# A change to a kernel

A Trainium2 kernel in raw Bass. Each change is traced through the code before it is run; then its result is given, and at the end why.

## The inputs

From the reference program:

~~~python
D_MODEL = 1024
BATCH = 1
SEQ = 256
DEPTH = 2
CHUNK = 64
RET_HEADS = 4
RET_DK = 128
RET_DV = 256
CA_HEADS = 8
CA_DH = 64
CA_LEFT_CHUNKS = 8
REL_CLIP = 256
DA_HEADS = 4
DA_DH = 64
Q_BLOCK = 128
FFN_HIDDEN = -(-8 * D_MODEL // (3 * 256)) * 256
ROPE_THETA = 10000.0
LN_EPS = 1e-5
NEG_INF = -1e30
DEEPNORM_ALPHA = (2.0 * DEPTH) ** 0.25
DEEPNORM_BETA = (8.0 * DEPTH) ** -0.25
N_BRANCHES = 3
RET_QK_W = RET_HEADS * RET_DK
RET_V_W = RET_HEADS * RET_DV
CA_W = CA_HEADS * CA_DH
DA_QK_W = 2 * DA_HEADS * DA_DH
DA_V_W = DA_HEADS * 2 * DA_DH
IN_WIDTHS = (RET_QK_W, RET_QK_W, RET_V_W, RET_V_W, CA_W, CA_W, CA_W, DA_QK_W, DA_QK_W, DA_V_W, N_BRANCHES * D_MODEL)
IN_IS_VALUE = (False, False, True, False, False, False, True, False, False, True, False)
IN_TOTAL = sum(IN_WIDTHS)
PLE_DIM = 256
D_FF = 2752
M_HEADS = 4
M_HEAD_DIM = 256
M_WIDTH = M_HEADS * M_HEAD_DIM
M_CHUNK = 64
CONV_K = 4
A_Q_HEADS = 16
A_KV_HEADS = 4
A_HEAD_DIM = 64
WINDOW = 128
EPS = 1e-6
def setup_inputs(seed=0):
    out = dict(first_inputs(seed))
    for name, value in second_inputs(seed + 1).items():
        if name != "x":
            out[name + "_2"] = value
    return out
def setup_inputs(seed=0):
    import zlib
    import numpy as np
    out = dict(_drawn_inputs(seed))
    spreads = {}
    factors = {'ret_norm_g': 8.0,
     'ca_rel_bias': 8.0,
     'da_lambda_q1': 8.0,
     'da_lambda_k1': 2.721,
     'da_lambda_q2': 7.694,
     'da_lambda_k2': 7.15,
     'da_norm_g': 8.0,
     'w_branch_b': 4.731,
     'b_merge': 8.0,
     'ffn1_norm_2': 3.943,
     'mix_norm_2': 3.29,
     'm_conv_b_2': 54.379,
     'm_igate_b_2': 200.0,
     'm_out_norm_2': 5.442,
     'a_q_norm_2': 8.0,
     'a_k_norm_2': 8.0,
     'a_sinks_2': 27.095,
     'ffn2_norm_2': 4.027,
     'ple_norm_2': 36.626}
    for name, (base, spread) in spreads.items():
        noise = np.random.default_rng([zlib.crc32(name.encode()), seed]).standard_normal(out[name].shape)
        drawn = base * np.exp(spread * noise) if base else spread * noise
        out[name] = __import__('jax').numpy.asarray(drawn.astype(out[name].dtype))
    for name, factor in factors.items():
        out[name] = (out[name] * factor).astype(out[name].dtype)
    return out
~~~

## The kernel

This version passes the check below. Parts that the changes do not touch are left out, as marked.

~~~python
import math
from contextlib import ExitStack
import concourse.bass as bass
import numpy as np
from concourse import mybir
F32 = mybir.dt.float32
F32R = mybir.dt.float32r
I32 = mybir.dt.int32
ALU = mybir.AluOpType
ACT = mybir.ActivationFunctionType
AXX = mybir.AxisListType.X
P = 128
S = 256
R = S // P
D = 1024
KT = D // P
DEPTH = 2
CHUNK = 64
NEG = -1e30
UNIT = 1024
NRAW = 6
NS = 4
RH, RDK, RDV = 4, 128, 256
CH, CDH = 8, 64
GH = 8
DH, DDH = 4, 64
F1 = 2816
ALPHA = (2.0 * DEPTH) ** 0.25
LN_EPS = 1e-5
ROPE_THETA = 10000.0
F2 = 2752
EPS = 1e-6
MH, MDH = 4, 256
CONV_K = 4
AH, AKV, ADH = 16, 4, 64
WINDOW = 128
PLE = 256
class Step:
    def __init__(self, after_o=None, after_t=None, b=None, c=None, dst=None, first=None, form=None,
                 g=None, gate=None, h=None, half=None, heads=None, i=None, j=None, kept=None,
                 kg=None, kind=None, kt0=None, last=None, last_chunks=None, lhs=None, m=None,
                 made=None, n=None, new=None, nk=None, nth=None, o=None, of=None, off=None,
                 old=None, pair=None, roped=None, rows=None, s=None, scale=None, slot=None,
                 src=None, t=None, table=None, tile=None, u=None, which=None, width=None):
        self.after_o = after_o
        self.after_t = after_t
        self.b = b
        self.c = c
        self.dst = dst
        self.first = first
        self.form = form
        self.g = g
        self.gate = gate
        self.h = h
        self.half = half
        self.heads = heads
        self.i = i
        self.j = j
        self.kept = kept
        self.kg = kg
        self.kind = kind
# ... lines 62 to 64 left out
        self.lhs = lhs
# ... lines 66 to 71 left out
        self.o = o
        self.of = of
        self.off = off
        self.old = old
        self.pair = pair
        self.roped = roped
        self.rows = rows
        self.s = s
        self.scale = scale
        self.slot = slot
        self.src = src
        self.t = t
        self.table = table
        self.tile = tile
        self.u = u
        self.which = which
        self.width = width
class Plan:
    def __init__(self):
        self.steps = []
        self.units = []
        self.t = self.s = self.o = self.rows = self.roped = self.probs = self.n_gate = 0
        self.d = [0, 0]
        self.cc = {}
    def add(self, kind, **kw):
        self.steps.append(Step(kind=kind, **kw))
        return self.steps[-1]
    def begin(self):
        kept, self.steps = self.steps, []
        return kept
    def weave(self, before, dense, side):
        n, done, put = sum(st.kind == "unit" for st in dense), 0, 0
        self.steps = before
        for st in dense:
            self.steps.append(st)
            if st.kind == "unit":
                done += 1
                upto = len(side) * done // n
                self.steps += side[put:upto]
                put = upto
    def count(self, name):
        self.cc[name] = self.cc.get(name, 0) + 1
        return self.cc[name]
    def next_t(self):
        self.t += 1
        return self.t - 1
    def next_s(self):
        self.s += 1
        return self.s - 1
    def next_o(self):
        self.o += 1
        return self.o - 1
    def unit(self, w, lhs, kt0, nk, n, pair, nth, first, last, after_t, form="rows"):
        u = len(self.units)
        self.units.append((w, kt0, nk, n))
        self.add("unit", u=u, lhs=lhs, kt0=kt0, nk=nk, n=n, pair=pair, nth=nth, first=first, last=last,
                 after_t=after_t, form=form)
        return u
    def next_d(self, pair):
        self.d[pair] += 1
        return self.d[pair] - 1
    def chunk(self, w, lhs, nkt, n, pair, after_t, form="rows"):
        nth = self.next_d(pair)
        per = UNIT // n
        groups = [(k, min(per, nkt - k)) for k in range(0, nkt, per)]
        for i, (k0, nk) in enumerate(groups):
            u = self.unit(w, lhs, k0, nk, n, pair, nth, i == 0, i == len(groups) - 1, after_t, form)
        return Step(u=u, pair=pair, nth=nth)
def plan_block1():
    p = Plan()
    def split_rows(src, dst, nkt, scale=1.0, rows=0, after_o=0):
        for r in range(R):
            for kg in range(0, nkt, 4):
                last = p.next_t()
                p.add("split", t=last, src=src, dst=dst, tile=r, kg=kg, scale=scale, rows=rows, after_o=after_o)
        return last
    def project(w, cols, name, to_pair):
        c = p.chunk((w, cols), "x", KT, cols[0][1] - cols[0][0], to_pair, t_x)
        return c
    t_x = split_rows("x", "x", KT)
    p.add("lambda")
    q = {}
    for i, (name, c0, buf, off) in enumerate([
            ("rq", 0, "rq", 0), ("rk", 512, "rk", 0), ("rv0", 1024, "rv", 0), ("rv1", 1536, "rv", 512)]):
        c = p.chunk(("w_in", [(c0, c0 + 512)]), "x", KT, 512, i % 2, t_x)
        q[name] = p.add("keep", c=c, dst=buf, off=off)
        if name in ("rq", "rk"):
            q[name + "_rope"] = p.add("rope", of=q[name], src=buf, heads=RH, half=RDK // 2, table="ret", n=p.count("roped"))
    for j in range(2):
        c = p.chunk(("w_in", [(2048 + 512 * j, 2560 + 512 * j)]), "x", KT, 512, j, t_x)
        p.add("ret_gate", c=c, j=j)
    before = p.begin()
    for base, names in ((3072, ("cq", "ck", "cv")), (4608, ("dq", "dk", "dv"))):
        for i, name in enumerate(names):
            c = p.chunk(("w_in", [(base + 512 * i, base + 512 * i + 512)]), "x", KT, 512, len(q) % 2, t_x)
            q[name] = p.add("keep", c=c, dst=name, off=0)
            if name in ("dq", "dk"):
                q[name + "_rope"] = p.add("rope", of=q[name], src=name, heads=GH, half=DDH // 2, table="da",
                                          n=p.count("roped"))
    dense = p.begin()
    for src in ("rq", "rk"):
        for r in range(R):
            t_r = p.next_t()
            p.add("turn", t=t_r, src=src, dst="qT" if src == "rq" else "kT", tile=r, roped=q[src + "_rope"].n, kept=None)
    for i in range(RH + 1):
        if i < RH:
            q["ret_s", i] = p.add("ret_s", h=i, s=p.next_s(), after_t=t_r)
        if i >= 1:
            p.add("ret_pv", h=i - 1, s=q["ret_s", i - 1].s, o=p.next_o(), kept=(q["rv0"], q["rv1"]))
    p.add("ret_fin", rows=p.count("rows"))
    t_a = split_rows("rg", "oa", KT, rows=p.cc["rows"])
    p.weave(before, dense, p.begin())
    def gate(b, j, pair):
        c0 = 6144 + b * D + 512 * j
        c = p.chunk(("w_in", [(c0, c0 + 512)]), "x", KT, 512, pair, t_x)
        p.add("gate", c=c, b=b, j=j, n=p.count("gates"))
    def merge(b, j, w, lhs, nkt, t_l, pair):
        c = p.chunk((w, [(512 * j, 512 * j + 512)]), lhs, nkt, 512, pair, t_l)
        p.add("merge", c=c, b=b, j=j, n=2 * b + j + 1, rows=p.count("rows") if b == 2 and j == 1 else None)
    before = p.begin()
    for j in range(2):
        gate(0, j, j)
    for j in range(2):
        merge(0, j, "w_branch_a", "oa", KT, t_a, j)
    for b in (1, 2):
        for j in range(2):
            gate(b, j, j)
    dense = p.begin()
    for src in ("cq", "ck"):
        for r in range(R):
            t_c = p.next_t()
            p.add("turn", t=t_c, src=src, dst="qT" if src == "cq" else "kT", tile=r, roped=None, kept=q[src])
    tt = {}
    for i in range(CH + 2):
        if i < CH:
            p.add("ca_s", h=i, s=p.next_s(), after_t=t_c)
        if 1 <= i <= CH:
            tt[i - 1] = p.next_t()
            p.add("probs_T", h=i - 1, t=tt[i - 1], of="ca", n=i, slot=(i - 1) % 4)
        if i >= 2:
            h = i - 2
            if h % 4 == 0:
                o = p.next_o()
            p.add("ca_pv", h=h, o=o, t=tt[h], kept=q["cv"])
            if h % 4 == 3:
                p.add("ca_out", h=h, o=o)
    t_b = split_rows("cq", "ob", 4, after_o=o + 1)
    for src in ("dq", "dk"):
        for r in range(R):
            t_d = p.next_t()
            p.add("turn", t=t_d, src=src, dst="qT" if src == "dq" else "kT", tile=r, roped=q[src + "_rope"].n, kept=None)
    for i in range(DH + 2):
        if i < DH:
            for m in range(2):
                p.add("da_s", g=2 * i + m, s=p.next_s(), after_t=t_d)
            p.add("da_mix", h=i, n=p.count("mixed"))
        if 1 <= i <= DH:
            tt[i - 1] = p.next_t()
            p.add("probs_T", h=i - 1, t=tt[i - 1], of="da", n=i, slot=(2 * (i - 1)) % 4)
        if i >= 2:
            p.add("da_pv", h=i - 2, o=p.next_o(), t=tt[i - 2], kept=q["dv"])
    p.add("da_fin", rows=p.count("rows"))
    t_c2 = split_rows("dq", "oc", 4, rows=p.cc["rows"])
    p.weave(before, dense, p.begin())
    for b, w, lhs, t_l in ((1, "w_branch_b", "ob", t_b), (2, "w_branch_c", "oc", t_c2)):
        for j in range(2):
            merge(b, j, w, lhs, 4, t_l, j)
    t_m = split_rows("merged", "x", KT, scale=0.5, rows=p.cc["rows"])
    for j in range(2):
        c = p.chunk(("w_out", [(512 * j, 512 * j + 512)]), "x", KT, 512, j, t_m)
        p.add("resid", c=c, n=j, old=ALPHA, new=1.0)
    p.add("norm", which=0, rows=p.count("rows"))
    t_x2 = split_rows("x", "x", KT, rows=p.cc["rows"])
    plan_ffn(p, "w_ffn_in", "w_ffn_in", "w_ffn_out", F1, F1, t_x2, old=ALPHA, new=1.0)
    p.add("norm", which=1, rows=p.count("rows"))
    return p
def plan_ffn(p, w_gate, w_up, w_down, width, up_at, t_x, old=1.0, new=0.5):
    nch = -(-width // 256)
    turned = None
    for c in range(nch + 1):
        if c < nch:
            w = min(256, width - 256 * c)
            if w_gate == w_up:
                sel = (w_gate, [(256 * c, 256 * c + w), (up_at + 256 * c, up_at + 256 * c + w)])
            else:
                sel = ((w_gate, w_up), [(256 * c, 256 * c + w)])
            ch = p.chunk(sel, "x", KT, 2 * w, c % 2, t_x)
            p.add("swiglu", c=ch, i=c, width=w)
            made = ch
        if c >= 1:
            pw = min(256, width - 256 * (c - 1))
            turned = p.next_t()
            p.add("split_act", t=turned, i=c - 1, width=pw, made=before)
        before = made
    kt = -(-width // P)
    nth = [p.next_d(0), p.next_d(1)]
# ... lines 268 to 275 left out
def plan_block2():
    p = Plan()
    def split_rows(src, dst, nkt, scale=1.0, rows=0, after_o=0):
        for r in range(R):
            for kg in range(0, nkt, 4):
                last = p.next_t()
                p.add("split", t=last, src=src, dst=dst, tile=r, kg=kg, scale=scale, rows=rows, after_o=after_o)
        return last
    def rms(which):
        p.add("rms", which=which, n=p.count("rms"), rows=p.count("rows"))
        return split_rows("merged", "x", KT, rows=p.cc["rows"])
    def ffn(name, which):
        plan_ffn(p, name + "_w_gate", name + "_w_up", name + "_w_down", F2, None, rms(which))
    p.add("p_split")
    ffn("ffn1", 0)
    t_x = rms(1)
    def kept_rows(name, c0, dst, off, pair):
        c = p.chunk(("w_in", [(c0, c0 + 512)]), "x", KT, 512, pair, t_x)
        q[name] = p.add("keep_kv" if name == "akv" else "keep", c=c, dst=dst, off=off)
    def convolved(i, pair):
        c = p.chunk(("w_in", [(256 * i, 256 * i + 256)]), "x", KT, 256, pair, t_x, form="features")
        p.add("conv", c=c, i=i)
        q["conv", i] = c
    q = {}
    c = p.chunk(("w_in", [(4096, 4104)]), "x", KT, 8, 0, t_x)
    p.add("m_log", c=c)
    for i, (name, c0, dst, off) in enumerate([("aq0", 4104, "aqk", 0), ("aq1", 4616, "aqk", 512),
                                              ("akv", 5128, "aqk", 1024)]):
        kept_rows(name, c0, dst, off, (i + 1) % 2)
    p.add("a_norm", kept=(q["aq0"], q["aq1"], q["akv"]))
    before = p.begin()
    for i in range(4):
        for k in range(2):
            convolved(2 * i + k, k)
            if i or k:
                p.add("conv_silu", i=2 * i + k - 1, c=q["conv", 2 * i + k - 1])
        if i < 2:
            kept_rows(f"mv{i}", 2048 + 512 * i, "mv", 512 * i, 0)
        else:
            c = p.chunk(("w_in", [(3072 + 512 * (i - 2), 3584 + 512 * (i - 2))]), "x", KT, 512, 0, t_x)
            p.add("m_gate", c=c, j=i - 2, which="gt_a")
    p.add("conv_silu", i=7, c=q["conv", 7])
    dense = p.begin()
    for r in range(R):
        for half in range(3):
            t_a = p.next_t()
            p.add("a_turn", t=t_a, tile=r, half=half)
    tt = {}
    def window_head(i):
        if i < AH:
            p.add("aa_s", h=i, s=p.next_s(), after_t=t_a)
        if 1 <= i <= AH:
            tt[i - 1] = p.next_t()
            p.add("probs_T", h=i - 1, t=tt[i - 1], of="aa", n=i, slot=(i - 1) % 4)
        if i >= 2:
            h = i - 2
            if h % 4 == 0:
                q["o"] = p.next_o()
            p.add("aa_pv", h=h, o=q["o"], t=tt[h], kept=q["akv"])
            if h % 4 == 3:
                p.add("aa_out", h=h, o=q["o"])
    for i in range(AH + 2):
        window_head(i)
    t_a2 = split_rows("aqk", "ha", KT, after_o=q["o"] + 1)
    p.weave(before, dense, p.begin())
    before = p.begin()
    gates2 = []
    for of, which, c0 in (("hm", "gt", 5640), ("ha", "gt_a", 6664)):
        for j in range(2):
            cg = p.chunk(("w_in", [(c0 + 512 * j, c0 + 512 * j + 512)]), "x", KT, 512, j, t_x)
            p.add("gate2", c=cg, of=of, which=which, j=j)
            gates2.append(cg)
    for j in range(2):
        cp = p.chunk(("w_branch_a", [(512 * j, 512 * j + 512)]), "ha", KT, 512, j, t_a2)
        p.add("merge2", c=cp, gate=gates2[2 + j], which="gt_a", j=j, first=True)
    dense = p.begin()
    for h in range(MH):
        p.add("m_arow", h=h, s=p.next_s())
    p.add("m_floor")
    for i in range(MH + 2):
        if i < MH:
            p.add("m_s", h=i, s=p.next_s())
        if 1 <= i <= MH:
            tt[i - 1] = p.next_t()
            p.add("probs_T", h=i - 1, t=tt[i - 1], of="m", n=MH + AH + i, slot=i - 1)
        if i >= 2:
            p.add("m_pv", h=i - 2, o=p.next_o(), t=tt[i - 2], kept=(q["mv0"], q["mv1"]))
    p.add("m_fin", rows=p.count("rows"))
    t_m = split_rows("mo", "hm", KT, rows=p.cc["rows"])
    p.weave(before, dense, p.begin())
    for j in range(2):
        cp = p.chunk(("w_branch_m", [(512 * j, 512 * j + 512)]), "hm", KT, 512, j, t_m)
        p.add("merge2", c=cp, gate=gates2[j], which="gt", j=j, first=False, rows=p.count("rows") if j == 1 else None)
    t_g = split_rows("merged", "x", KT, scale=0.5, rows=p.cc["rows"])
    for j in range(2):
        c = p.chunk(("w_out", [(512 * j, 512 * j + 512)]), "x", KT, 512, j, t_g)
        p.add("resid", c=c, n=j, old=1.0, new=1.0)
    ffn("ffn2", 2)
    t_p = rms(3)
    for j in range(2):
        cg = p.chunk(("ple_gate_w", [(512 * j, 512 * j + 512)]), "x", KT, 512, 0, t_p)
        p.add("gate2", c=cg, which="gt", j=j)
        nth = p.next_d(1)
        u = p.unit(("ple_proj_w", [(512 * j, 512 * j + 512)]), "p", 0, PLE // P, 512, 1, nth, True, True, None)
        p.add("ple", c=Step(u=u, pair=1, nth=nth), gate=cg, which="gt", j=j)
    return p
class Memory:
    def __init__(self, nc, base, end):
        self.nc, self.base, self.end = nc, base, end
    def at(self, name, offset, shape, dt=F32):
        offset = (offset + 63) // 64 * 64
        size = int(np.prod(shape[1:])) * 4
        assert self.base + offset + size <= self.end, (name, self.base + offset + size - self.end)
        return self.nc.alloc_sbuf_tensor_at(name, list(shape), dt, offset=self.base + offset), offset + size
def build(nc, plan1, plan2, a):
    plans = [plan1, plan2]
    with ExitStack() as ctx:
        def sem(name):
            return ctx.enter_context(nc.semaphore(name))
        psum = [ctx.enter_context(nc.psum_tensor(f"bank{i}", [P, 512], F32)) for i in range(8)]
        DB, TB, SB, OB = psum[0:4], psum[4:6], psum[6], psum[7]
# ... lines 397 to 410 left out
        rows = sem("rows")
        roped = sem("roped")
# ... lines 413 to 416 left out
        gates = sem("gates")
# ... lines 418 to 443 left out
        fence = nc.alloc_sbuf_tensor("fence", [P, 16], F32)
# ... lines 445 to 458 left out
        def buf(name, shape, dt=F32, at=None):
            nonlocal o
            if at is None:
                b[name], o = mem.at(name, o, shape, dt)
            else:
                b[name], end = mem.at(name, at, shape, dt)
                return end
# ... lines 466 to 470 left out
        c0 = o
# ... lines 472 to 552 left out
        LAMBDA_DOT, G_RET, G_DA, LAM_INIT = 384, 0, 256, 640
        def slot_counts(u_total):
            return [-(-(u_total - s) // NRAW) for s in range(NRAW)]
# ... lines 556 to 558 left out
        with nc.Block() as block:
            @block.sync
            def _(sp):
                sp.dma_start(x[:, :, :], a["x"].rearrange("(r p) d -> p r d", p=P)).then_inc(c_loaded, 16)
                for u in range(NRAW):
                    sp.dma_start(raw[:, u, :], a["weights"][u]).then_inc(w_loaded[u], 16)
            @block.scalar
            def _(act):
                act.dma_start(ident[:, :], a["ident"]).then_inc(c_loaded, 16)
                act.dma_start(b["decay"][:, :, :], a["decay"]).then_inc(c_loaded, 16)
                act.dma_start(b["rope"][:, :, :, :], a["rope"]).then_inc(c_loaded, 16)
                act.dma_start(b["dmask"][:, :], a["dmask"]).then_inc(c_loaded, 16)
                act.wait_ge(c_loaded, 80)
        for block_no, plan in enumerate(plans):
# ... lines 573 to 578 left out
            with nc.Fori(0, DEPTH) as layer:
                with nc.Block() as block:
                    @block.sync
                    def _(sp):
                        for u in range(NRAW, U + NRAW):
                            w = u - NRAW if u < U else NRAW * ((U - 1 - (u - U)) // NRAW) + (u - U)
                            slot = u % NRAW if u < U else u - U
                            sp.wait_ge(lo_done, w + 1)
                            at = unit_base[block_no] + layer * U + u
                            sp.dma_start(raw[:, slot, :],
                                         a["weights"][bass.ds(at, 1)].rearrange("o p n -> p (o n)"))\
                              .then_inc(w_loaded[slot], 16)
                    @block.gpsimd
                    def _(pool):
                        chain = [0]
                        def link(ins):
                            chain[0] += 1
                            ins.then_inc(pool_chain, 1)
                            pool.wait_ge(pool_chain, chain[0])
# ... lines 598 to 601 left out
                        for st in steps:
                            if st.kind == "rope":
                                c = st.of.c
                                if st.n > 1:
                                    pool.wait_ge(roped, st.n - 1)
                                for r in range(R):
                                    pool.wait_ge(d_done[2 * c.pair + r], c.nth + 1)
# ... lines 609 to 621 left out
                                    if r == R - 1:
                                        last.then_inc(roped, 1)
                                    else:
                                        link(last)
# ... lines 626 to 632 left out
                            elif st.kind == "a_norm":
                                for kept in st.kept:
                                    for r in range(R):
                                        pool.wait_ge(d_done[2 * kept.c.pair + r], kept.c.nth + 1)
                                for r in range(R):
                                    if r:
# ... lines 639 to 654 left out
                    def _(act):
                        chain = [0]
                        def link(ins):
                            chain[0] += 1
                            ins.then_inc(act_chain, 1)
                            act.wait_ge(act_chain, chain[0])
                        def split_high(u):
                            used = plan.units[u][2] * plan.units[u][3]
                            s = u % NRAW
                            act.wait_ge(w_loaded[s], 16 * (slot_base[block_no][s] + u // NRAW + 1) + layer * (16 * cnt[block_no][s]))
                            act.activation(wh[:, u % NS, 0:used], raw[:, s, 0:used], ACT.Copy).then_inc(hi_done, 1)
                        def row(name):
                            return a[name][bass.ds(layer, 1)].rearrange("o p n -> p (o n)")
                        def param_loads_1():
                            act.dma_start(b["vec"][:, :], row("vec")).then_inc(p_vec, 16)
                            act.dma_start(b["bias"][:, :, :].rearrange("p h n -> p (h n)"), row("bias")).then_inc(p_bias, 16)
                            act.dma_start(b["b_merge"][:, :], row("b_merge")).then_inc(p_gate, 16)
                            act.dma_start(b["ln"][:, :, :].rearrange("p h n -> p (h n)"), row("ln1")).then_inc(p_norm, 16)
# ... lines 673 to 683 left out
                        for st in steps:
# ... lines 685 to 728 left out
                            elif k in ("ca_s", "da_s"):
                                n = st.h if k == "ca_s" else st.g
                                act.wait_ge(maxed, n + 1 + (CH if k == "da_s" else 0))
                                for r in (1, 0):
                                    part = b["Pn"][:, n % 4, 0:256] if r else b["Pn"][:, n % 4, 256:384]
# ... lines 734 to 747 left out
                            elif k == "gate":
                                for r in range(R):
                                    act.wait_ge(d_done[2 * st.c.pair + r], st.c.nth + 1)
                                g = b["gt_c" if st.b == 2 else "gt"][:, st.j, :, :]
                                act.activation(g, g, ACT.Tanh, scale=0.5).then_inc(gates, 1)
                            elif k == "rms":
                                if st.which:
# ... lines 755 to 792 left out
                            elif k == "m_arow":
                                act.wait_ge(maxed, AH + st.h + 1)
                                for r in (1, 0):
                                    part = b["Pn"][:, st.h, 0:256] if r else b["Pn"][:, st.h, 256:384]
# ... lines 797 to 838 left out
                    def _(dve):
                        chain = [0]
                        def link(ins):
                            chain[0] += 1
                            ins.then_inc(dve_chain, 1)
                            dve.wait_ge(dve_chain, chain[0])
                        def split_low(u):
                            used = plan.units[u][2] * plan.units[u][3]
                            dve.wait_ge(hi_done, u + 1)
                            dve.tensor_tensor(wl[:, u % NS, 0:used], raw[:, u % NRAW, 0:used],
                                              wh[:, u % NS, 0:used].bitcast(F32), ALU.subtract).then_inc(lo_done, 1)
                        def rsqrt(n, x_in, scale, eps):
                            vv, yy, tt = v[:, 0:n], y[:, 0:n], tn[:, 0:n]
                            link(dve.tensor_scalar(vv, x_in, scale, eps, ALU.mult, ALU.add))
                            link(dve.tensor_scalar(yy.bitcast(I32), vv.bitcast(I32), 1, None, ALU.arith_shift_right))
                            link(dve.tensor_scalar(yy.bitcast(I32), yy.bitcast(I32), -1.0, float(0x5f3759df),
                                                   ALU.mult, ALU.add))
                            for _ in range(4):
                                link(dve.tensor_tensor(tt, yy, yy, ALU.mult))
                                link(dve.tensor_tensor(tt, tt, vv, ALU.mult))
                                link(dve.tensor_scalar(tt, tt, -0.5, 1.5, ALU.mult, ALU.add))
                                link(dve.tensor_tensor(yy, yy, tt, ALU.mult))
                            return yy
                        for u in range(NS):
                            split_low(u)
                        for st in steps:
# ... lines 865 to 942 left out
                            elif k == "da_mix":
                                dve.wait_ge(soft, CH + 2 * st.h + 2)
                                link(dve.reciprocal(rc[:, 0:4], sm[:, 4 * st.h:4 * st.h + 4]))
                                link(dve.tensor_scalar(c1[:, 0:2], rc[:, 2:4], lamv[:, 4:5], None, ALU.mult))
# ... lines 947 to 973 left out
                            elif k == "merge":
                                dve.wait_ge(unit_done, st.c.u + 1)
                                dve.wait_ge(gates, st.n)
                                for r in range(R):
                                    bank = 2 * st.c.pair + r
# ... lines 979 to 997 left out
                            elif k == "norm":
                                for bank in range(4):
                                    dve.wait_ge(d_done[bank], st.last_chunks[bank // 2] + 1)
                                dve.wait_ge(p_norm, 16 * (st.which + 1))
                                for r in range(R):
                                    for j in range(2):
# ... lines 1004 to 1015 left out
                            elif k == "rms":
                                dve.wait_ge(sumsq, 2 * st.n)
                                rs = rsqrt(R, ss2[:, 0:R], 1.0 / D, EPS)
                                slot, count = {0: (0, 1), 1: (1, 1), 2: (0, 3), 3: (1, 2)}[st.which]
                                dve.wait_ge(p_gain[slot], 16 * count)
                                for r in range(R):
                                    last = dve.scalar_tensor_tensor(b["merged"][:, r, :], x[:, r, :], rs[:, r:r + 1],
# ... lines 1023 to 1063 left out
                            elif k == "a_norm":
                                for r in range(R):
                                    dve.wait_ge(squared, r + 1)
                                    dve.tensor_reduce(ssq[:, 20 * r:20 * r + 20], b["sq"][:, :].rearrange(
                                        "p (h k) -> p h k", h=AH + AKV), AXX, ALU.add).then_inc(summed, 1)
                                dve.wait_ge(summed, R)
                                rs = rsqrt(40, ssq, 1.0 / ADH, EPS)
# ... lines 1071 to 1078 left out
                            elif k == "m_arow":
# ... lines 1080 to 1086 left out
                                dve.tensor_tensor_reduce(b["Pn"][:, h, 256:384], SB[:, 0:128], b["masks"][:, 0, 128:256], 1.0,
                                                         0.0, ALU.add, ALU.max, mx2[:, h:h + 1]).then_inc(s_done, 1)
                                dve.wait_ge(s_done, st.s + 1)
                                dve.tensor_scalar(nmx2[:, h:h + 5:4], mx2[:, h:h + 5:4], -1.0, None, ALU.mult).then_inc(maxed, 1)
                            elif k == "m_floor":
                                dve.wait_ge(maxed, AH + MH)
                                dve.tensor_tensor(fl, nb, nmx2[:, 0:8], ALU.add).then_inc(floored, 1)
                            elif k == "m_s":
                                dve.wait_ge(s_ready, st.s + 1)
                                dve.wait_ge(soft, AH + st.h + 1)
                                h = st.h
                                for r in (1, 0):
# ... lines 1099 to 1119 left out
                            elif k == "aa_s":
# ... lines 1121 to 1127 left out
                                dve.tensor_tensor_reduce(b["Pn"][:, n % 4, 256:384], SB[:, 256:384], b["masks"][:, 1, 128:256],
                                                         ADH ** -0.5, sink, ALU.add, ALU.max, mx2[:, n:n + 1]).then_inc(s_done, 1)
                                dve.wait_ge(s_done, st.s + 1)
                                ins = dve.tensor_scalar(nmx2[:, n:n + 17:16], mx2[:, n:n + 17:16], -1.0, None, ALU.mult)
# ... lines 1132 to 1151 left out
                            elif k in ("merge2", "ple"):
                                dve.wait_ge(unit_done, st.c.u + 1)
                                for r in range(R):
                                    dve.wait_ge(d_done[2 * st.gate.pair + r], st.gate.nth + 1)
                                for r in range(R):
                                    bank = 2 * st.c.pair + r
# ... lines 1158 to 1180 left out
                    def _(pe):
                        def turned(t):
                            pe.wait_ge(t_done[t % 2], t // 2 + 1)
                            if t:
                                pe.wait_ge(t_done[(t - 1) % 2], (t - 1) // 2 + 1)
                        for st in steps:
# ... lines 1187 to 1220 left out
                            elif k in ("split", "split_act", "turn", "a_turn", "probs_T"):
# ... lines 1222 to 1224 left out
                                if k == "split":
                                    if st.rows:
                                        pe.wait_ge(rows, st.rows)
                                    if st.after_o:
                                        pe.wait_ge(o_done, st.after_o)
                                    src = [b[st.src][:, st.tile, (st.kg + i) * P:(st.kg + i + 1) * P] for i in range(4)]
                                elif k == "split_act":
# ... lines 1232 to 1234 left out
                                elif k == "a_turn":
                                    pe.wait_ge(a_normed, st.tile + 1)
                                    if st.half == 2:
                                        src = [b["akd"][:, st.tile, i, :, :].rearrange("p a k -> p (a k)") for i in range(AKV)]
                                    else:
                                        src = [b["aqk"][:, st.tile, (4 * st.half + i) * P:(4 * st.half + i + 1) * P] for i in range(4)]
                                elif k == "turn":
                                    if st.roped:
                                        pe.wait_ge(roped, st.roped)
                                    else:
                                        for r in range(R):
                                            pe.wait_ge(d_done[2 * st.kept.c.pair + r], st.kept.c.nth + 1)
                                    src = [b[st.src][:, st.tile, i * P:(i + 1) * P] for i in range(4)]
                                else:
# ... lines 1249 to 1277 left out
                            elif k == "m_arow":
# ... lines 1279 to 1291 left out
                                pe.matmul(SB[:, P:S], lb[:, 1, h, :], tri[:, 0:P], start=False, stop=False)
                                pe.matmul(SB[:, P:S], ib[:, 1, h, :], ident[:, :], start=False, stop=True).then_inc(s_ready, 1)
                            elif k == "m_s":
                                if st.s:
# ... lines 1296 to 1302 left out
                            elif k == "m_pv":
# ... lines 1304 to 1306 left out
                                for kept in st.kept:
                                    for r in range(R):
                                        pe.wait_ge(d_done[2 * kept.c.pair + r], kept.c.nth + 1)
                                pt = b["PT"][:, st.h % 2, :]
                                vs = [b["mv"][:, r, st.h * MDH:(st.h + 1) * MDH] for r in range(R)]
                                pe.matmul(OB[:, 0:MDH], pt[:, 0:P], vs[0], start=True, stop=True)
                                pe.matmul(OB[:, MDH:512], pt[:, P:S], vs[0], start=True, stop=False)
                                pe.matmul(OB[:, MDH:512], pt[:, S:384], vs[1], start=False, stop=True).then_inc(o_ready, 1)
                            elif k == "aa_s":
                                if st.s:
# ... lines 1317 to 1320 left out
                                pe.matmul(SB[:, 0:256], qT[:, P:S], kT, start=True, stop=True)
                                pe.matmul(SB[:, 256:384], qT[:, 0:P], kT[:, 0:P], start=True, stop=True).then_inc(s_ready, 1)
                            elif k == "aa_pv":
                                turned(st.t)
# ... lines 1325 to 1327 left out
                                for r in range(R):
                                    pe.wait_ge(d_done[2 * st.kept.c.pair + r], st.kept.c.nth + 1)
                                pt = b["PT"][:, st.h % 2, :]
                                kv = st.h // 4
# ... lines 1332 to 1338 left out
                            elif k == "ret_pv":
# ... lines 1340 to 1342 left out
                                for kept in st.kept:
                                    for r in range(R):
                                        pe.wait_ge(d_done[2 * kept.c.pair + r], kept.c.nth + 1)
                                pr = b["Pn"][:, st.h % 4, :]
                                vs = [b["rv"][:, r, st.h * RDV:(st.h + 1) * RDV] for r in range(R)]
                                pe.matmul(OB[:, 0:RDV], pr[:, 0:P], vs[0], start=True, stop=True)
                                pe.matmul(OB[:, RDV:512], pr[:, P:S], vs[0], start=True, stop=False)
                                pe.matmul(OB[:, RDV:512], pr[:, S:384], vs[1], start=False, stop=True).then_inc(o_ready, 1)
                            elif k in ("ca_pv", "da_pv"):
                                turned(st.t)
# ... lines 1353 to 1355 left out
                                for r in range(R):
                                    pe.wait_ge(d_done[2 * st.kept.c.pair + r], st.kept.c.nth + 1)
                                pt = b["PT"][:, st.h % 2, :]
                                if k == "ca_pv":
# ... lines 1360 to 1372 left out
            def _(sp):
                last = 1 if plan2.steps else 0
                for s in range(NRAW):
                    sp.wait_ge(w_loaded[s], 16 * (slot_base[last][s] + DEPTH * cnt[last][s] + 1))
                sp.dma_start(a["out"].rearrange("(r p) d -> p r d", p=P), x[:, :, :]).then_inc(stored, 16)
                sp.wait_ge(stored, 16)
def constants():
# ... lines 1380 to 1388 left out
    rope = np.zeros((S, 2, 96), f)
# ... lines 1390 to 1394 left out
    m = np.zeros((P, S), f)
    m[:CHUNK, 192:] = NEG * DDH ** 0.5
    c["dmask"] = m
    i, j = np.arange(P)[:, None], np.arange(S)[None, :]
# ... lines 1399 to 1403 left out
def weight_stream(inputs, plans, suffixes):
    total = sum(DEPTH * len(p.units) for p in plans) + NRAW
    out = np.zeros((total, P, UNIT), np.float32)
    at = 0
    for plan, suffix in zip(plans, suffixes):
        for l in range(DEPTH):
            for (names, cols), kt0, nk, n in plan.units:
                names = (names,) if isinstance(names, str) else names
                mats = [inputs[name + suffix][l] for name in names]
                k0, k1 = kt0 * P, min((kt0 + nk) * P, mats[0].shape[0])
                part = np.concatenate([m[k0:k1, c0:c1] for m in mats for c0, c1 in cols], 1)
                full = np.zeros((nk * P, n), np.float32)
                full[:k1 - k0] = part
                out[at, :, :nk * n] = full.reshape(nk, P, n).transpose(1, 0, 2).reshape(P, nk * n)
                at += 1
    return out
def spread(*vectors):
    v = np.concatenate([np.asarray(x, np.float32).reshape(DEPTH, -1) for x in vectors], 1)
    return np.ascontiguousarray(np.broadcast_to(v[:, None, :], (DEPTH, P, v.shape[1])))
def finish_plan(p):
    n = m = g2 = 0
    seen_t = None
    last_chunks = [0, 0]
    o = 0
    for st in p.steps:
        if st.kind in ("split", "split_act"):
            n += 1
            st.n = n
        if st.kind == "resid":
            last_chunks[st.c.pair] = st.c.nth
        if st.kind == "unit":
            if st.after_t == seen_t or st.lhs == "p":
                st.after_t = None
            else:
                seen_t = st.after_t
        if st.kind == "swiglu":
            st.m = m
            m += 1
        if st.kind == "gate2":
            g2 += 1
            st.n = g2
        if st.kind in ("norm", "rms"):
            st.last_chunks = tuple(last_chunks)
        if st.o is not None:
            o = st.o
        if st.kind in ("ret_fin", "da_fin", "m_fin"):
            st.o = o
    return p
def kernel(**inputs):
# ... lines 1453 to 1481 left out
    a = {k[3:]: nc.dram_tensor(k, v.shape, F32, kind="ExternalInput").ap() for k, v in arrays.items()}
    a["out"] = nc.dram_tensor("out", (S, D), F32, kind="ExternalOutput").ap()
# ... lines 1484 to 1487 left out
~~~

## The check

Each version is built for the chip and then run in the instruction-level simulator with its race detector on. The run must end, and the outputs must be finite and agree with the reference within bounds. A version can fail by a data race, a semaphore race, a deadlock, NaN or inf, wrong values, a read of memory that it has not written, or a refusal by the build. The simulator fills memory that was never written with NaN and refuses most reads of bytes that still belong to an earlier tile. The race detector takes semaphore waits and drains, with what follows from them, as order. Queue order serves between TensorE's matmuls and transposes, except in the row-tile case below; on another engine it does not order a compute instruction's write after an earlier compute instruction's read, whatever the distance. It also counts as data races, when nothing orders them, two engines on one PSUM bank and 32-partition quadrant, reads included; two matmuls from different row tiles of one tiling mode into one bank and quadrant; and two Pool instructions in which different Q7 cores both read or both write the same 16 partitions, the cores being counted from each operand's start partition. A wait on an engine's compute instruction covers its earlier compute instructions. Most reads of SBUF or PSUM bytes last written under another tensor's name are refused, padding included.

## Change 1, to the kernel above

~~~diff
--- before.py
+++ after.py
@@ -20,6 +20,7 @@
 UNIT = 1024
 NRAW = 6
 NS = 4
+LAG = 2
 RH, RDK, RDV = 4, 128, 256
 CH, CDH = 8, 64
 GH = 8
@@ -103,12 +104,19 @@
         n, done, put = sum(st.kind == "unit" for st in dense), 0, 0
         self.steps = before
         for st in dense:
+            if st.kind == "unit":
+                while any(sd.t == st.after_t for sd in side[put:]):
+                    self.steps.append(side[put])
+                    put += 1
             self.steps.append(st)
             if st.kind == "unit":
                 done += 1
-                upto = len(side) * done // n
-                self.steps += side[put:upto]
+                upto = max(put, len(side) * done // n)
+                self.steps += [sd for sd in side[put:upto] ]
                 put = upto
+    def pause(self, n):
+        for _ in range(n):
+            self.add("pause")
     def count(self, name):
         self.cc[name] = self.cc.get(name, 0) + 1
         return self.cc[name]
@@ -151,24 +159,56 @@
     t_x = split_rows("x", "x", KT)
     p.add("lambda")
     q = {}
+    for i, name in enumerate(("cq", "ck", "cv")):
+        c = p.chunk(("w_in", [(3072 + 512 * i, 3584 + 512 * i)]), "x", KT, 512, i % 2, t_x)
+        q[name] = p.add("keep", c=c, dst=name, off=0)
+    before = p.begin()
     for i, (name, c0, buf, off) in enumerate([
             ("rq", 0, "rq", 0), ("rk", 512, "rk", 0), ("rv0", 1024, "rv", 0), ("rv1", 1536, "rv", 512)]):
-        c = p.chunk(("w_in", [(c0, c0 + 512)]), "x", KT, 512, i % 2, t_x)
+        c = p.chunk(("w_in", [(c0, c0 + 512)]), "x", KT, 512, (i + 1) % 2, t_x)
         q[name] = p.add("keep", c=c, dst=buf, off=off)
         if name in ("rq", "rk"):
             q[name + "_rope"] = p.add("rope", of=q[name], src=buf, heads=RH, half=RDK // 2, table="ret", n=p.count("roped"))
     for j in range(2):
-        c = p.chunk(("w_in", [(2048 + 512 * j, 2560 + 512 * j)]), "x", KT, 512, j, t_x)
+        c = p.chunk(("w_in", [(2048 + 512 * j, 2560 + 512 * j)]), "x", KT, 512, (j + 1) % 2, t_x)
         p.add("ret_gate", c=c, j=j)
-    before = p.begin()
-    for base, names in ((3072, ("cq", "ck", "cv")), (4608, ("dq", "dk", "dv"))):
-        for i, name in enumerate(names):
-            c = p.chunk(("w_in", [(base + 512 * i, base + 512 * i + 512)]), "x", KT, 512, len(q) % 2, t_x)
-            q[name] = p.add("keep", c=c, dst=name, off=0)
-            if name in ("dq", "dk"):
-                q[name + "_rope"] = p.add("rope", of=q[name], src=name, heads=GH, half=DDH // 2, table="da",
-                                          n=p.count("roped"))
-    dense = p.begin()
+    for i, name in enumerate(("dq", "dk", "dv")):
+        c = p.chunk(("w_in", [(4608 + 512 * i, 5120 + 512 * i)]), "x", KT, 512, (i + 1) % 2, t_x)
+        q[name] = p.add("keep", c=c, dst=name, off=0)
+        if name in ("dq", "dk"):
+            q[name + "_rope"] = p.add("rope", of=q[name], src=name, heads=GH, half=DDH // 2, table="da",
+                                      n=p.count("roped"))
+    def gate(b, j, pair):
+        c0 = 6144 + b * D + 512 * j
+        c = p.chunk(("w_in", [(c0, c0 + 512)]), "x", KT, 512, pair, t_x)
+        p.add("gate", c=c, b=b, j=j, n=p.count("gates"))
+    def merge(b, j, w, lhs, nkt, t_l, pair):
+        c = p.chunk((w, [(512 * j, 512 * j + 512)]), lhs, nkt, 512, pair, t_l)
+        p.add("merge", c=c, b=b, j=j, n=2 * b + j + 1, rows=p.count("rows") if b == 2 and j == 1 else None)
+    for j in range(2):
+        gate(0, j, j)
+    dense_a = p.begin()
+    for src in ("cq", "ck"):
+        for r in range(R):
+            t_c = p.next_t()
+            p.add("turn", t=t_c, src=src, dst="qT" if src == "cq" else "kT", tile=r, roped=None, kept=q[src])
+    tt = {}
+    for i in range(CH + LAG + 1):
+        if i < CH:
+            p.add("ca_s", h=i, s=p.next_s(), after_t=t_c)
+        if LAG <= i < CH + LAG:
+            h = i - LAG
+            tt[h] = p.next_t()
+            p.add("probs_T", h=h, t=tt[h], of="ca", n=h + 1, slot=h % 4)
+        if i > LAG:
+            h = i - LAG - 1
+            if h % 4 == 0:
+                o = p.next_o()
+            p.add("ca_pv", h=h, o=o, t=tt[h], kept=q["cv"])
+            if h % 4 == 3:
+                p.add("ca_out", h=h, o=o)
+    p.pause(2)
+    t_b = split_rows("cq", "ob", 4, after_o=o + 1)
     for src in ("rq", "rk"):
         for r in range(R):
             t_r = p.next_t()
@@ -179,43 +219,8 @@
         if i >= 1:
             p.add("ret_pv", h=i - 1, s=q["ret_s", i - 1].s, o=p.next_o(), kept=(q["rv0"], q["rv1"]))
     p.add("ret_fin", rows=p.count("rows"))
+    p.pause(5)
     t_a = split_rows("rg", "oa", KT, rows=p.cc["rows"])
-    p.weave(before, dense, p.begin())
-    def gate(b, j, pair):
-        c0 = 6144 + b * D + 512 * j
-        c = p.chunk(("w_in", [(c0, c0 + 512)]), "x", KT, 512, pair, t_x)
-        p.add("gate", c=c, b=b, j=j, n=p.count("gates"))
-    def merge(b, j, w, lhs, nkt, t_l, pair):
-        c = p.chunk((w, [(512 * j, 512 * j + 512)]), lhs, nkt, 512, pair, t_l)
-        p.add("merge", c=c, b=b, j=j, n=2 * b + j + 1, rows=p.count("rows") if b == 2 and j == 1 else None)
-    before = p.begin()
-    for j in range(2):
-        gate(0, j, j)
-    for j in range(2):
-        merge(0, j, "w_branch_a", "oa", KT, t_a, j)
-    for b in (1, 2):
-        for j in range(2):
-            gate(b, j, j)
-    dense = p.begin()
-    for src in ("cq", "ck"):
-        for r in range(R):
-            t_c = p.next_t()
-            p.add("turn", t=t_c, src=src, dst="qT" if src == "cq" else "kT", tile=r, roped=None, kept=q[src])
-    tt = {}
-    for i in range(CH + 2):
-        if i < CH:
-            p.add("ca_s", h=i, s=p.next_s(), after_t=t_c)
-        if 1 <= i <= CH:
-            tt[i - 1] = p.next_t()
-            p.add("probs_T", h=i - 1, t=tt[i - 1], of="ca", n=i, slot=(i - 1) % 4)
-        if i >= 2:
-            h = i - 2
-            if h % 4 == 0:
-                o = p.next_o()
-            p.add("ca_pv", h=h, o=o, t=tt[h], kept=q["cv"])
-            if h % 4 == 3:
-                p.add("ca_out", h=h, o=o)
-    t_b = split_rows("cq", "ob", 4, after_o=o + 1)
     for src in ("dq", "dk"):
         for r in range(R):
             t_d = p.next_t()
@@ -231,11 +236,19 @@
         if i >= 2:
             p.add("da_pv", h=i - 2, o=p.next_o(), t=tt[i - 2], kept=q["dv"])
     p.add("da_fin", rows=p.count("rows"))
+    p.pause(5)
     t_c2 = split_rows("dq", "oc", 4, rows=p.cc["rows"])
-    p.weave(before, dense, p.begin())
-    for b, w, lhs, t_l in ((1, "w_branch_b", "ob", t_b), (2, "w_branch_c", "oc", t_c2)):
+    side = p.begin()
+    for j in range(2):
+        merge(0, j, "w_branch_a", "oa", KT, t_a, j)
+    for b in (1, 2):
         for j in range(2):
-            merge(b, j, w, lhs, 4, t_l, j)
+            gate(b, j, j)
+    for j in range(2):
+        merge(1, j, "w_branch_b", "ob", 4, t_b, j)
+    p.weave(before, dense_a + p.begin(), side)
+    for j in range(2):
+        merge(2, j, "w_branch_c", "oc", 4, t_c2, j)
     t_m = split_rows("merged", "x", KT, scale=0.5, rows=p.cc["rows"])
     for j in range(2):
         c = p.chunk(("w_out", [(512 * j, 512 * j + 512)]), "x", KT, 512, j, t_m)
@@ -315,40 +328,35 @@
             c = p.chunk(("w_in", [(3072 + 512 * (i - 2), 3584 + 512 * (i - 2))]), "x", KT, 512, 0, t_x)
             p.add("m_gate", c=c, j=i - 2, which="gt_a")
     p.add("conv_silu", i=7, c=q["conv", 7])
-    dense = p.begin()
-    for r in range(R):
-        for half in range(3):
-            t_a = p.next_t()
-            p.add("a_turn", t=t_a, tile=r, half=half)
-    tt = {}
-    def window_head(i):
-        if i < AH:
-            p.add("aa_s", h=i, s=p.next_s(), after_t=t_a)
-        if 1 <= i <= AH:
-            tt[i - 1] = p.next_t()
-            p.add("probs_T", h=i - 1, t=tt[i - 1], of="aa", n=i, slot=(i - 1) % 4)
-        if i >= 2:
-            h = i - 2
-            if h % 4 == 0:
-                q["o"] = p.next_o()
-            p.add("aa_pv", h=h, o=q["o"], t=tt[h], kept=q["akv"])
-            if h % 4 == 3:
-                p.add("aa_out", h=h, o=q["o"])
-    for i in range(AH + 2):
-        window_head(i)
-    t_a2 = split_rows("aqk", "ha", KT, after_o=q["o"] + 1)
-    p.weave(before, dense, p.begin())
-    before = p.begin()
     gates2 = []
     for of, which, c0 in (("hm", "gt", 5640), ("ha", "gt_a", 6664)):
         for j in range(2):
             cg = p.chunk(("w_in", [(c0 + 512 * j, c0 + 512 * j + 512)]), "x", KT, 512, j, t_x)
             p.add("gate2", c=cg, of=of, which=which, j=j)
             gates2.append(cg)
-    for j in range(2):
-        cp = p.chunk(("w_branch_a", [(512 * j, 512 * j + 512)]), "ha", KT, 512, j, t_a2)
-        p.add("merge2", c=cp, gate=gates2[2 + j], which="gt_a", j=j, first=True)
-    dense = p.begin()
+    dense_a = p.begin()
+    p.pause(6)
+    for r in range(R):
+        for half in range(3):
+            t_a = p.next_t()
+            p.add("a_turn", t=t_a, tile=r, half=half)
+    tt = {}
+    for i in range(AH + LAG + 1):
+        if i < AH:
+            p.add("aa_s", h=i, s=p.next_s(), after_t=t_a)
+        if LAG <= i < AH + LAG:
+            h = i - LAG
+            tt[h] = p.next_t()
+            p.add("probs_T", h=h, t=tt[h], of="aa", n=h + 1, slot=h % 4)
+        if i > LAG:
+            h = i - LAG - 1
+            if h % 4 == 0:
+                q["o"] = p.next_o()
+            p.add("aa_pv", h=h, o=q["o"], t=tt[h], kept=q["akv"])
+            if h % 4 == 3:
+                p.add("aa_out", h=h, o=q["o"])
+    p.pause(2)
+    t_a2 = split_rows("aqk", "ha", KT, after_o=q["o"] + 1)
     for h in range(MH):
         p.add("m_arow", h=h, s=p.next_s())
     p.add("m_floor")
@@ -361,8 +369,13 @@
         if i >= 2:
             p.add("m_pv", h=i - 2, o=p.next_o(), t=tt[i - 2], kept=(q["mv0"], q["mv1"]))
     p.add("m_fin", rows=p.count("rows"))
+    p.pause(5)
     t_m = split_rows("mo", "hm", KT, rows=p.cc["rows"])
-    p.weave(before, dense, p.begin())
+    side = p.begin()
+    for j in range(2):
+        cp = p.chunk(("w_branch_a", [(512 * j, 512 * j + 512)]), "ha", KT, 512, j, t_a2)
+        p.add("merge2", c=cp, gate=gates2[2 + j], which="gt_a", j=j, first=True)
+    p.weave(before, dense_a + p.begin(), side)
     for j in range(2):
         cp = p.chunk(("w_branch_m", [(512 * j, 512 * j + 512)]), "hm", KT, 512, j, t_m)
         p.add("merge2", c=cp, gate=gates2[j], which="gt", j=j, first=False, rows=p.count("rows") if j == 1 else None)
@@ -1425,6 +1438,7 @@
     seen_t = None
     last_chunks = [0, 0]
     o = 0
+    p.steps = [st for st in p.steps if st.kind != "pause"]
     for st in p.steps:
         if st.kind in ("split", "split_act"):
             n += 1
~~~

### Trace

1. The diff, hunk by hunk.
   - `LAG = 2` is a new constant.
   - `weave` flushes side steps through `t == st.after_t` before a unit, and `upto` becomes a max with `put`. `pause` adds empty steps.
   - Block 1: cq/ck/cv are projected first. rq, rk, rv, ret_gate, dq, dk, dv and gate 0 form `dense_a`, with pairs changed.
   - Block 1 side order becomes ca, ob split, ret, oa split, da, oc split. The ca loop uses LAG. It touches Pn, PT, qT, kT, SB, OB, TB and the counters s, t, o, rows, roped.
   - Merge 0, gates 1 and 2, and merge 1 follow `dense_a`; merge 2 comes after the weave.
   - Block 2: gate2 moves into the first dense list, aa uses LAG, and aa and m form one side list. It touches gt, gt_a, Pn, PT, ha and hm.
   - `finish_plan` drops the pause steps.

2. Do the list captures hold what is intended? `before = p.begin()` keeps the prologue and cq/ck/cv. `dense_a = p.begin()` keeps the projections and gate 0. `side = p.begin()` keeps the attention steps. The `p.begin()` inside the `weave` call keeps the merges and gates. Unit numbers are given at creation, in the order prologue, `dense_a`, merges, merge 2, which is also the final step order. The raw, wh and wl rings, which go by `u`, keep their order.

3. Can a side step precede its producer? This could deadlock, since every compute engine walks one step list. Block 1 dense units: rq, rk, rv0, rv1 give 16; ret_gate reaches 24; dq, dk, dv reach 36; gate 0 reaches 44; merge 0 reaches 52; four gates reach 68; merge 1 (two units per chunk) reaches 72. Side lengths: turns 4; ca 8+8+8+2=26, to 30; pause to 32; ob split to 34; ret turns to 38; ret loop to 46; ret_fin 47; pause 52; oa split 56; da turns 60; da 20, to 80; da_fin 81; pause 86; oc split 88.

4. With `upto = max(put, len(side) * done // n)`, that is 88·done/72, the first ret turn (index 34) lands after unit 29. rq's rope follows unit 4 and rk's follows unit 8. ret_pv comes later still, with rv1 kept after unit 16. ret_fin (index 46) lands after unit 39, with the second ret_gate after unit 24. The first da turn (index 56) lands at unit 47; dv's keep follows unit 36. The ca steps use only `before`. Every producer precedes its consumer.

5. Does the flush serve merges? After unit 44, put is 53. Before unit 45, `st.after_t` is t_a, held by index 55, so put becomes 56. At unit 45, 88·45//72=55 and the max keeps 56, so nothing is emitted twice. t_b lies at index 33, long since placed. At unit 72, upto is 88 and no step is lost. `after_t` equal to t_x matches no side step, and no woven unit has `None`, so a side step without `t` cannot match by accident.

6. Block 2: conv with mv or m_gate gives 8 units per trip, 32 in all; gate2 reaches 48 and merge2 56. Side: pause 6, turns 12, aa 52 to 64, pause 66, ha split 70, m_arow 74, m_floor 75, m loop 87, m_fin 88, pause 93, hm split 97. m_arow (index 70) lands at unit 41, after every conv. m_s begins at unit 44. The ha split is through by unit 48, where upto is 83, before merge2's first unit 49. No forward wait arises.

7. Are counters with fixed offsets upset? `maxed` for da is `n + 1 + CH` and `da_mix` waits `soft` at `CH + 2 * st.h + 2`. ca still wholly precedes da, and ret takes no printed share of either. `roped` stays rq 1, rk 2, dq 3, dk 4. `rows` stays ret_fin 1, da_fin 2, merge 3. Gates stay in b,j order, so `2 * b + j + 1` holds. o is ca 0–1, ret 2–5, da 6–9; ob's `after_o=o + 1` is 2. `ret_fin` gets `st.o` 5 from `finish_plan`. In block 2, AH heads still precede m.

8. Does the longer lag overwrite Pn early? At i=4, ca_s(4) reuses slot 0. probs_T(0) was issued at i=2, before it on TensorE. The new contents follow `s_ready` of ca_s(4), and the check lets that wait cover TensorE's earlier reads. ca_s(5) against probs_T(1), at i=3, closes likewise. aa at i=15 reuses slot 3 of head 11, transposed at i=13.

9. PT is `st.h % 2`. In the new loop trip i holds probs_T(i−2), then pv(i−3), so pv(h−2) still precedes probs_T(h) on TensorE. The copy into PT needs that transpose's result, which covers the older read.

10. Crossing of phases: ret_s(0) rewrites Pn[0] after its `s_ready`, issued after probs_T(7). da_s then follows ret_pv(3) on TensorE. qT and kT are rewritten by ret turns issued after ca_s(7), so the copy waits on a transpose behind those reads. For banks, SB, TB and OB use `st.s`, `st.t` and `st.o`, all numbered in the side list's order; DB pairs use `next_d` in dense order. TensorE finishing matmuls in program order, as the Trainium skill states, supports these closures.

11. gt in block 1: gate 0 writes it from unit 40, merge 0 reads it, and gate 1 rewrites it after merge 0, as before. gt_c is written only by b=2. In block 2, m_gate's gt_a still precedes gate2's gt_a in dense order, with the same conv steps between; merge2 waits `st.gate.nth + 1` on steps already placed.

12. Could an address overlap break the new phase order? The ob split (indices 32 and 33) now precedes the turns' reads of rq and rk and the reads of rv. gt is now filled before the rg split, and in block 2 during aa. The offsets are in lines 466 to 470 and 472 to 552, left out, so any overlap cannot be decided; no printed line places these names together. oa, ob and oc keep distinct names, and the old code already had ha and hm alive together: with 22 side steps over 24 units, 22·23//24=21 put hm splits before ha's last unit.

13. `turned(t)` repeats for t_x after t_a, because `seen_t` changes. Those are older cumulative counts and are met at once. The pause steps are removed before any engine reads the list, so they only affect spacing in `weave`.

14. Weighed: no certain fault appears. The riskiest access is ret_s writing Pn after ca with LAG 2; TensorE order before `s_ready` closes it. The remaining doubt is the undisclosed layout and vector scratch, which would show as a race or as another tensor's data. The forecast is that the version passes.

Verdict before the run: it passes the check (chance of passing: 73 in 100).

### Result

The version passed the check.

## Why change 1 passed

A near version deadlocked:

~~~text
DeadlockException: Deadlock detected!
simulate(): machine quiescent with 12 timeline(s) still parked — deadlock:
  Core 0: ACT waits for PE, PE waits for ACT.
  The program has branches, so an instruction said to be still to come may never run.
  Core 0: ACT is stuck at I-1917 (RegisterAlu, just before kernel.py:674): unit_done (Sem108) is 56 and must be >= 57. PE I-3362 (Matmult, kernel.py:1228) adds 1 on each pass of its loop, and PE is stuck in that loop at I-4368; 388 more instructions would add to it.
[cut]
~~~

From that version to this one:

~~~diff
--- before.py
+++ after.py
@@ -105,9 +105,13 @@
         self.steps = before
         for st in dense:
+            if st.kind == "unit":
+                while any(sd.t == st.after_t for sd in side[put:]):
+                    self.steps.append(side[put])
+                    put += 1
             self.steps.append(st)
             if st.kind == "unit":
                 done += 1
-                upto = len(side) * done // n
-                self.steps += [sd for sd in side[put:upto] if sd.kind != "pause"]
+                upto = max(put, len(side) * done // n)
+                self.steps += [sd for sd in side[put:upto] ]
                 put = upto
     def pause(self, n):
@@ -1435,4 +1439,5 @@
     last_chunks = [0, 0]
     o = 0
+    p.steps = [st for st in p.steps if st.kind != "pause"]
     for st in p.steps:
         if st.kind in ("split", "split_act"):
~~~

The place most likely to break is `weave`, because TensorE runs one in-order step list: a unit that waits for the transposes of a split placed later in that list can never start. The code decides this.

In block 1's woven part, merge 0 opens at unit 45. The splits behind its `t_a` sit at side indices 52 to 55. After 44 units, `len(side) * done // n` is 88·44//72 = 53, so only indices 0 to 52 are placed. The loop `while any(sd.t == st.after_t for sd in side[put:])` emits 53, 54 and 55 before the unit, and `max(put, ...)` keeps them from being emitted twice.

The near version lacks that loop. Its message has `unit_done` at 56 with 57 required. Twelve prologue units (cq, ck, cv) plus 44 woven ones make 56, so the stopped unit is the first of merge 0. TensorE likely waits there for a split that it and ScalarE reach only later, while ScalarE waits for that unit.

Filtering pauses in `finish_plan` only removes the placeholders, which `weave` now leaves in the list. The other waits, `t_b` at index 33 and block 2's `t_a2` at index 69 (83 placed before its first unit), were safe without the loop.

On a chip. No chip run of this version is shown, and a pass in the simulator leaves that open.

The trace in hindsight. Step 12 is loose on `gt`: its j = 1 half is placed after the first rg split (index 52), which follows unit 44 directly, and in block 2 after unit 40, where 69 side steps are placed and aa (up to index 63) is over; no conclusion rests on this. Step 5 decided it: 53 placed after unit 44, `t_a` at index 55, and the flush before unit 45; the near version's count of 56 agrees with this. Recounts of 88 and 97 side steps, and of 72 and 56 units, hold. Step 12 rested on the left-out buffer offsets, and step 7 partly on left-out `ret_s` code; the pass settles both for the simulator only.

To carry over. When steps for in-order engines are interleaved by a proportional count, compute for each dense unit that waits on a side step how many side steps are placed before it, and check that the awaited one is among them.
